# Two-layer transformer with compressed, selected and windowed attention over prompt and sample tokens

A Trainium2 kernel in raw Bass, and a series of changes to it. Each change is traced through the code, then its result is given.

The kernel runs `DEPTH` = 2 layers over 512 prompt rows and 32 sample rows, with `x` held in SBUF the whole time. The sync queue streams weights into the two slots of `WI` and `WO` and cache pages into `CR`; the Pool queue loads the parameters `PR` and stores caches and states. The Tensor engine multiplies and transposes into the eight banks of `PS`, the Scalar engine applies the activations, and the Vector engine does the elementwise steps and copies results out of PSUM. Each engine has its own program, and semaphores order them by running counts written as `at(l, per_layer, n)`. Some semaphores get opening increments, so that the first waits on a free buffer pass.

## The inputs

The reference program's inputs, by name, type and shape:

~~~text
x_prompt: float32 [1, 512, 1024]
x_sample: float32 [8, 4, 1024]
cache_kv_cmp: float32 [2, 160, 128, 2, 2, 64]
cache_kv_slc: float32 [2, 160, 128, 2, 2, 64]
state_kv_win: float32 [2, 8, 512, 2, 2, 64]
state_pool: float32 [2, 8, 15, 256]
page_table: int32 [8, 16]
ln_g: float32 [2, 3, 1024]
ln_b: float32 [2, 3, 1024]
ffn_w_in: float32 [2, 2, 1024, 5632]
ffn_w_out: float32 [2, 2, 2816, 1024]
w_in: float32 [2, 1024, 2072]
w_o: float32 [2, 1024, 1024]
cmp_pe: float32 [2, 2, 32, 64]
cmp_w1: float32 [2, 2, 32, 64, 64]
cmp_w2: float32 [2, 2, 64, 64]
gm_ln_g: float32 [2, 256]
gm_ln_b: float32 [2, 256]
gm_ws: float32 [2, 4, 128, 128]
gm_b: float32 [2, 4, 128]
pool_w: float32 [2, 4, 64, 64]
pool_scale: float32 [2, 256]
~~~

## The kernel

This version passes the check below. Parts that the changes do not touch are left out, as marked.

~~~python
import numpy as np
import concourse.bass as bass
from concourse import mybir
from contextlib import ExitStack
F32 = mybir.dt.float32
BF16 = mybir.dt.bfloat16
I32 = mybir.dt.int32
ACT = mybir.ActivationFunctionType
ALU = mybir.AluOpType
X = mybir.AxisListType.X
ds = bass.ds
P = 128
DEPTH, D, DFF = 2, 1024, 2816
TP, B, TS = 512, 8, 4
NS = B * TS
T = TP + NS
TH = T // 2
KD, KF = D // P, DFF // P
PAST, PAGE, NPG = 2048, 128, 16
HD, SCALE = 64, 64 ** -0.5
ALPHA = (2 * DEPTH) ** 0.25
EPS, NEG = 1e-5, -1e30
CW, NCH = 352, 6
PJW = CW * NCH
C_KV, C_GT, C_U, C_V, C_P = 512, 1280, 1304, 1560, 1816
NT = TP // P
ROWS = [P] * NT + [NS]
NW = 4
NC_S, NC_P = PAST // 16 - 1, TP // 16 - 1
NTOP = 13
WINS = (2, 4, 8, 16)
NWI, NWO, NCR = 50, 22, 18
CR_DMAS = 4 * NPG + 1 + 2 * 2 * NPG + 2 * 2 * NPG
CONST = {}
# ... lines 35 to 40 left out
NCONST = _at
PAR = {}
# ... lines 43 to 47 left out
NPAR = _at
def at(l, per_layer, n):
    return l * per_layer + n
def build(nc, x_in, wi, wo, cmp_t, slc_k, slc_v, win_k, win_v, win_rows, hist_rows, table, par, consts, tri,
          o_x, o_cmp_p, o_cmp_s, o_slc_p, o_slc_s, o_win_p, o_win_s, o_pool_p, o_pool_s, o_gv):
    ctx = ExitStack()
    sb = lambda n, s, d=F32: ctx.enter_context(nc.sbuf_tensor(n, s, d))
    sem = lambda n: ctx.enter_context(nc.semaphore(n))
    with ctx:
        x = sb("x", [P, KD, T])
        R = sb("R", [P, KD * T])
        WI = sb("WI", [P, 2, 16, P])
        WO = sb("WO", [P, 2, KF * P])
        H = sb("H", [P, KF * T])
        CR = sb("CR", [P, 2, 4096])
# ... lines 63 to 69 left out
        OT = sb("OT", [P, 3, 4, NS])
        Z = sb("Z", [P, 3264])
        C = sb("C", [P, NCONST])
        PR = sb("PR", [P, NPAR])
        TRI = sb("TRI", [P, 2, P], BF16)
# ... lines 75 to 77 left out
        PS = ctx.enter_context(nc.psum_tensor("PS", [P, 8, 512], F32))
# ... lines 79 to 101 left out
        def cst(n, rows=P):
            a, w = CONST[n]
            return C[0:rows, a:a + w]
        def prm(n, rows=P):
            a, w = PAR[n]
            return PR[0:rows, a:a + w]
# ... lines 108 to 143 left out
        waited = sem("waited")
        def own(eng):
            eng.sem_inc(waited, 1)
        NST = 14
        block = ctx.enter_context(nc.Block())
        @block.sync
        def _(sp):
            def load_wi(l, s, p):
                sp.wait_ge(wi_done, at(l, NWI, s + 1))
                sp.dma_start(WI[:, p, :, :], wi[ds(l * NWI + s, 1), :, :].rearrange("o p (k n) -> p (o k) n", k=16)
                             ).then_inc(wi_full[p], 16)
# ... lines 155 to 158 left out
            def ffn(l, bi, bo):
                with sp.Fori(0, KF // 2) as i:
                    for p in range(2):
                        load_wi(l, bi + 2 * i + p, p)
                with sp.Fori(0, KD // 2) as i:
                    for p in range(2):
                        load_wo(l, bo + 2 * i + p, p)
# ... lines 166 to 171 left out
            with sp.Fori(0, DEPTH) as l:
# ... lines 173 to 201 left out
                                             src[ds(l * 160 + page, 1), :, :].rearrange("o p n -> p (o n)")
                                             ).then_inc(cr_full[p], 16)
                with sp.Fori(0, 2) as i:
                    for p in range(2):
                        load_wi(l, KF + 2 + 2 * i + p, p)
                ffn(l, KF + 6, KD + NCH)
            sp.wait_ge(x_ready, 24 * DEPTH + 1)
            sp.dma_start(o_x, x[:, :, :]).then_inc(out_stored, 16)
            sp.wait_ge(out_stored, 16)
        @block.gpsimd
        def _(pool):
            nc.gpsimd.memset(Qblk[:, :, :, :, :], 0.0)
            nc.gpsimd.memset(gmv[:, :, :], 1.0)
            nc.gpsimd.memset(vc[:, :, :], 0.0)
            pool.drain().then_inc(set_up, 1)
            with pool.Fori(0, DEPTH) as l:
                pool.wait_ge(x_ready, at(l, 24, 1))
                own(pool)
                pool.dma_start(PR[:, :], par[ds(l, 1), :, :].rearrange("o p n -> p (o n)")).then_inc(par_loaded, 16)
                pool.wait_ge(pj_freed, at(l, 30, 30 + 5))
                own(pool)
                lw = lambda t, n: t[ds(l, 1)].rearrange(n)
                pool.dma_start(lw(o_pool_p, "o s n -> (o s) n"), pj[P - 15:P, NT - 1, C_P:C_P + 256]).then_inc(stored, 16)
                ops = lw(o_pool_s, "o b s n -> (o b) s n")
                pool.dma_start(ops[:, 0:11, :], lw(hist_rows, "o b s n -> (o b) s n")[:, 4:15, :]).then_inc(stored, 16)
                pool.dma_start(lw(o_pool_s, "o b s n -> (o b) s n")[:, 11:15, :],
                               pj[0:NS, NT, C_P:C_P + 256]).then_inc(stored, 16)
                ows = lw(o_win_s, "o b s n -> (o b) s n")
                pool.dma_start(ows[:, 0:508, :], lw(win_rows, "o b s n -> (o b) s n")[:, 4:512, :]).then_inc(stored, 16)
                pool.wait_ge(rope_ready, at(l, 5, 5))
                own(pool)
                for i, (op, os) in enumerate(((o_cmp_p, o_cmp_s), (o_slc_p, o_slc_s), (o_win_p, None))):
# ... lines 234 to 236 left out
                    if os is not None:
                        pool.dma_start(lw(os, "o s n -> (o s) n"), pj[0:NS, NT, c0:c0 + 256]).then_inc(stored, 16)
                    else:
                        pool.dma_start(ows[:, 508:512, :], pj[0:NS, NT, c0:c0 + 256]).then_inc(stored, 16)
                pool.wait_ge(gv_ready, at(l, 1, 1))
                own(pool)
                pool.dma_start(lw(o_gv, "o s n -> (o s) n"), pj[0:NS, NT, C_V:C_V + 256]).then_inc(stored, 16)
            pool.wait_ge(stored, 16 * 11 * DEPTH)
        @block.tensor
        def _(pe):
            def mm(out, lhsT, rhs, start, stop):
                return nc.tensor.matmul(out, lhsT, rhs, start=start, stop=stop, skip_group_check=True)
            def ffn_in(l, f, bi, x_at):
                pe.wait_ge(x_ready, at(l, 24, x_at + 1))
                own(pe)
                with pe.Fori(0, KF // 2) as i:
                    for p in range(2):
                        pe.wait_ge(wi_full[p], 16 * (at(l, NWI // 2, bi // 2 + 1) + i))
                        pe.wait_ge(gu_freed, at(l, 44, 22 * f + p + 1) + 2 * i)
                        for side in range(2):
                            for k in range(KD):
                                for a in range(2):
                                    last = mm(PS[:, 4 * p + 2 * side + a, 0:TH], WI[:, p, 8 * side + k, :],
                                              x[:, k, a * TH:(a + 1) * TH], k == 0, k == KD - 1)
                        last.then_inc(wi_done, 1)
            def ffn_out(l, f, bo, y0):
                pe.wait_ge(gu_freed, at(l, 44, 22 * (f + 1) + 2))
                own(pe)
                with pe.Fori(0, KD // 2) as i:
                    for p in range(2):
                        pe.wait_ge(wo_full[p], 16 * (at(l, NWO // 2, bo // 2 + 1) + i))
                        pe.wait_ge(y_added, at(l, 24, y0 + p + 1) + 2 * i)
                        for k in range(KF):
                            for a in range(2):
                                last = mm(PS[:, 2 * p + a, 0:TH], WO[:, p, k * P:(k + 1) * P],
                                          h[:, k, a * TH:(a + 1) * TH], k == 0, k == KF - 1)
                        last.then_inc(wo_done, 1)
            def ln_stats(l, s):
                pe.wait_ge(sums_ready, at(l, 3, s + 1))
                for i, src in enumerate((ysum, qsum)):
                    for a in range(2):
                        last = mm(PS[:, 4 + 2 * i + a, 0:TH], ones, src[:, a * TH:(a + 1) * TH], True, True)
                last.then_inc(stats_ready, 1)
            def project(l):
                pe.wait_ge(x_ready, at(l, 24, 8 + 1))
                own(pe)
                with pe.Fori(0, NCH // 2) as i:
                    for p in range(2):
                        pe.wait_ge(wo_full[p], 16 * (at(l, NWO // 2, KD // 2 + 1) + i))
                        for t in range(5):
                            pe.wait_ge(pj_freed, at(l, 30, 5 * p + t + 1) + 10 * i)
                            for k in range(KD):
                                last = mm(PS[0:ROWS[t], t, 0:CW], x[:, k, t * P:t * P + ROWS[t]],
                                          WO[:, p, k * CW:(k + 1) * CW], k == 0, k == KD - 1)
                            last.then_inc(pj_ready, 1)
                        pe.drain().then_inc(wo_done, 1)
            def rows_to_cols(l):
                pe.wait_ge(rope_ready, at(l, 5, 5))
                for u in range(10):
# ... lines 296 to 307 left out
                    elif u == 8:
                        for g in range(4):
                            last = nc.tensor.transpose(bank[:, g * NS:(g + 1) * NS], pj[0:NS, NT, g * P:(g + 1) * P],
                                                       ident[0:NS, 0:NS])
                    else:
                        for i in range(2):
                            last = nc.tensor.transpose(bank[:, i * NS:(i + 1) * NS],
                                                       pj[0:NS, NT, C_KV + 256 * (i + 1):C_KV + 256 * (i + 1) + P],
                                                       ident[0:NS, 0:NS])
                    last.then_inc(tr_ready, 1)
            def compress(l):
                def second(l, v, base, n, prompt=False):
                    c, hb = v % 2, hidb[:, 2 + v % 2, :, :]
                    pe.wait_ge(hid_ready, base + v + 2)
                    pe.wait_ge(kc_ready, base + v + 1)
                    own(pe)
                    if c == 0:
                        last = mm(PS[0:HD, 2, 0:2 * n], w2[:, 0, :], hb[:, :, 0:n], True, True)
                    else:
                        for kv in range(2):
                            last = mm(PS[0:n, 1, kv * HD:(kv + 1) * HD], hb[:, kv, 0:n], w2[:, 1, :], True, True)
                    last.then_inc(w2_ready, 1)
                pe.wait_ge(wi_full[0], 16 * at(l, NWI // 2, KF // 2 + 1))
                pe.wait_ge(par_loaded, 16 * at(l, 1, 1))
                pev = prm("pe").rearrange("p (c a j) -> p c a j", c=2, a=2)
                for c in range(2):
                    for a in range(2):
                        for j in range(8):
                            last = mm(PS[0:HD, 7, c:c + 1], w1[:, 8 * c + j, a * HD:(a + 1) * HD],
                                      pev[:, c, a, j:j + 1], (a, j) == (0, 0), (a, j) == (1, 7))
                last.then_inc(pe_ready, 1)
                with pe.Fori(0, B // 2) as i:
                    base = at(l, 18, 0) + 4 * i
                    for v in range(4):
                        p, c = v // 2, v % 2
                        if c == 0:
                            pe.wait_ge(cr_full[p], 16 * (at(l, CR_DMAS, NPG) + NPG * i))
                        pe.wait_ge(cm_freed, base + v + 1)
                        pages = CR[:, p, :].rearrange("p (g n) -> p g n", g=NPG)
                        for j in range(8):
                            o = c * P + j * 16
                            last = mm(PS[:, 3 + v % 2, 0:256], w1[:, 8 * c + j, :], pages[:, :, o:o + 16],
                                      j == 0, j == 7)
                        last.then_inc(cm_ready, 1)
                        if c == 1:
                            pe.drain().then_inc(cr_freed, 1)
                        if v:
                            second(l, v - 1, base, NC_S)
                    second(l, 3, base, NC_S)
                base = at(l, 18, 16)
                pe.wait_ge(tr_freed, at(l, 10, 10 + 2))
                for v in range(2):
                    pe.wait_ge(cm_freed, base + v + 1)
                    for kv in range(2):
                        for j in range(8):
                            last = mm(PS[:, 3 + v, kv * 32:kv * 32 + 32], w1[:, 8 * v + j, :],
                                      T9[:, v, kv, :].rearrange("p (n j) -> p n j", j=8)[:, :, j], j == 0, j == 7)
                    last.then_inc(cm_ready, 1)
                pe.drain().then_inc(wi_done, 1)
                for v in range(2):
                    second(l, v, base, NC_P)
            def sample_softmax_and_pv(l, s0, d0, state_pv, br):
                pe.wait_ge(sm_dve, at(l, 18, d0))
                for a in range(2):
# ... lines 372 to 380 left out
            def sample_attention(l):
# ... lines 382 to 404 left out
                pe.wait_ge(sm_dve, at(l, 18, 5))
                pe.wait_ge(wi_full[1], 16 * at(l, NWI // 2, KF // 2 + 1))
                for c in range(NPG):
                    last = mm(PS[:, 3 + c // 8, c % 8 * 64:c % 8 * 64 + 64], expand[:, c, :], R[0:32, 864:928],
# ... lines 409 to 471 left out
            def prompt_compressed(l):
# ... lines 473 to 480 left out
                for t in range(NT):
                    pe.wait_ge(cp_dve, at(l, 9, 1 + 2 * t))
                    for hh in range(8):
                        o = 512 + t * 248 + (hh % 2 * 4 + hh // 2) * NC_P
                        last = nc.tensor.transpose(PS[0:NC_P, 4 + hh // 4, hh % 4 * P:(hh % 4 + 1) * P],
                                                   R[:, o:o + NC_P], ident)
                    last.then_inc(cp_pe, 1)
                    pe.wait_ge(cp_dve, at(l, 9, 2 + 2 * t))
                    for hh in range(8):
                        kv = hh % 2
                        last = mm(PS[:, 6, hh * HD:(hh + 1) * HD], R[0:NC_P, 1536 + hh * P:1536 + (hh + 1) * P],
                                  vcp[0:NC_P, kv * HD:kv * HD + HD], hh == 0, True)
                    last.then_inc(cp_pe, 1)
            def prompt_attention(l):
                def unit(u):
                    g8, hh = u // 8, u % 8
                    return g8 // 2, g8 % 2, hh % 2, hh // 2
                def scores(u):
                    t, br, kv, g = unit(u)
                    n = (t + 1) * P
                    if u >= 3:
                        pe.wait_ge(p_ready, at(l, 64, u - 2))
                    r = slice(kv * HD, kv * HD + HD)
                    mm(PS[:, u % 3, 0:n], qT[r, g, t * P:(t + 1) * P], kT[r, br, 0:n], True, False)
                    mm(PS[:, u % 3, n - P:n], TRI[:, 1, :], TRI[:, 0, :], False, True).then_inc(sc_ready, 1)
                def turn(u):
                    t, br, kv, g = unit(u)
                    pe.wait_ge(p_ready, at(l, 64, u + 1))
                    if u >= 2:
                        pe.wait_ge(ptc_ready, at(l, 64, u - 1))
                    for c in range(t + 1):
                        last = nc.tensor.transpose(PS[:, 3 + u % 2, c * P:(c + 1) * P],
                                                   pbuf[:, u % 2, c * P:(c + 1) * P], ident)
                    last.then_inc(pt_ready, 1)
                def times_v(u):
                    t, br, kv, g = unit(u)
                    g8, hh = u // 8, u % 8
                    pe.wait_ge(ptc_ready, at(l, 64, u + 1))
                    if hh == 0 and g8 >= 2:
                        pe.wait_ge(o_freed, at(l, 8, g8 - 1))
                    c0 = C_KV + 256 * (br + 1) + P + kv * HD
                    for c in range(t + 1):
                        last = mm(PS[:, 5 + g8 % 2, hh * HD:(hh + 1) * HD], ptbuf[:, u % 2, c * P:(c + 1) * P],
                                  pj[:, c, c0:c0 + HD], hh == 0 and c == 0, c == t)
                    last.then_inc(pv_done, 1)
                pe.wait_ge(cp_dve, at(l, 9, 9))
                for u in range(64 + 2):
                    if u < 64:
                        scores(u)
                    if 1 <= u <= 64:
                        turn(u - 1)
                    if u >= 2:
                        times_v(u - 2)
# ... lines 534 to 543 left out
            def pooling(l):
# ... lines 545 to 548 left out
                for g in range(4):
# ... lines 550 to 552 left out
                    for t in range(NT):
                        z = pj[:, t, c0:c0 + HD]
                        if t == 0:
                            mm(PS[0:HD, 5, 0:16], z, band0[:, g, :], True, False)
                            mm(PS[0:HD, 5, 16:P], z, band[:, g, 16:P], False, False)
                        else:
                            mm(PS[0:HD, 5, t * P:(t + 1) * P], z, band[:, g, 0:P], False, False)
                            mm(PS[0:HD, 5, t * P:t * P + 15], pj[:, t - 1, c0:c0 + HD], band[:, g, P:P + 15],
                               False, t == NT - 1)
                    mm(PS[0:HD, 6, 0:NS], pj[0:NS, NT, c0:c0 + HD], bandn[:, g, :], True, False)
                    mm(PS[0:HD, 6, 0:NS], prm("hist", 120)[:, g * HD:(g + 1) * HD], bandh[:, g, :], False, True)\
                        .then_inc(pd_ready, 1)
                    pe.wait_ge(pd_done, at(l, 4, g + 1))
                    if g >= 1:
                        pe.wait_ge(pl_done, at(l, 4, g))
                        own(pe)
                    pw = prm("pw", HD).rearrange("p (g e) -> p g e", g=4)
                    if g == 0:
                        pe.wait_ge(gm_done, at(l, 5, 5))
                        own(pe)
                    for a in range(2):
                        last = mm(PS[0:HD, (7, 4)[a], 0:TH], pw[:, g, :], Z[0:HD, a * TH:(a + 1) * TH], True, True)
                    last.then_inc(pl_ready, 1)
            def turn_rows(l):
                for k in range(6):
                    if k >= 2:
                        pe.wait_ge(ct_done, at(l, 6, k - 1))
                    c0 = k * P if k < 4 else C_U + (k - 4) * P
                    for t in range(NT):
                        nc.tensor.transpose(PS[:, 2 * (k % 2), t * P:(t + 1) * P], pj[:, t, c0:c0 + P], ident)
                    nc.tensor.transpose(PS[:, 2 * (k % 2) + 1, 0:NS], pj[0:NS, NT, c0:c0 + P], ident[0:NS, 0:NS])\
                        .then_inc(ct_ready, 1)
            def mixer_out(l):
                pe.wait_ge(ct_done, at(l, 6, 6))
                pe.wait_ge(pl_done, at(l, 4, 4))
                own(pe)
                with pe.Fori(0, 2) as i:
                    for p in range(2):
                        pe.wait_ge(wi_full[p], 16 * (at(l, NWI // 2, (KF + 2) // 2 + 1) + i))
                        for q in range(2):
                            pe.wait_ge(y_added, at(l, 24, 8 + 2 * p + q + 1) + 4 * i)
                            for k in range(KD):
                                for a in range(2):
                                    last = mm(PS[:, 2 * q + a, 0:TH], WI[:, p, 8 * q + k, :],
                                              cat[:, k, a * TH:(a + 1) * TH], k == 0, k == KD - 1)
                            last.then_inc(y_ready, 1)
                        pe.drain().then_inc(wi_done, 1)
            pe.sem_inc(wi_done, 2)
            pe.sem_inc(w2_ready, 1)
            pe.sem_inc(wo_done, 2)
            pe.sem_inc(cr_freed, 2)
            pe.wait_ge(con_loaded, 32)
            pe.wait_ge(x_loaded, 16)
            pe.wait_ge(set_up, 1)
            own(pe)
            with pe.Fori(0, DEPTH) as l:
                ffn_in(l, 0, 0, 0)
                ffn_out(l, 0, 0, 0)
                ln_stats(l, 0)
                project(l)
                rows_to_cols(l)
# ... lines 614 to 627 left out
        def _(act):
            def af(out, in_, func, **kw):
                return nc.scalar.activation(out, in_, func, **kw)
            def ffn_in(l, f):
                with act.Fori(0, KF // 2) as i:
                    for p in range(2):
                        act.wait_ge(wi_done, at(l, NWI, (KF + 6) * f + p + 3) + 2 * i)
                        act.wait_ge(gu_freed, at(l, 44, 22 * f + p + 1) + 2 * i)
                        af(sil[:, p, :, :], PS[:, 4 * p:4 * p + 2, 0:TH], ACT.Silu).then_inc(sil_ready, 1)
            def squares(l, s):
                with act.Fori(0, KD) as k:
                    act.wait_ge(y_added, at(l, 24, 8 * s + 3) + k)
                    af(sq, x[:, ds(k, 1), :].rearrange("p o t -> p (o t)"), ACT.Square).then_inc(sq_ready, 1)
            def ln(l, s):
                act.wait_ge(var_ready, at(l, 3, s + 1))
                af(rs, rs, ACT.Sqrt, bias=cst("eps")).then_inc(std_ready, 1)
                act.wait_ge(par_loaded, 16 * at(l, 1, 1))
                for k in range(KD):
                    act.wait_ge(xn_ready, at(l, 24, 8 * s + k + 1))
                    af(x[:, k, :], x[:, k, :], ACT.Identity, bias=lnp[:, s, 1, k:k + 1],
                       scale=lnp[:, s, 0, k:k + 1]).then_inc(x_ready, 1)
            def project(l):
                with act.Fori(0, NCH // 2) as i:
                    for p in range(2):
                        for t in range(5):
                            r = ROWS[t]
                            act.wait_ge(pj_ready, at(l, 30, 5 * p + t + 1) + 10 * i)
                            af(pj[0:r, t, ds(2 * CW * i + CW * p, CW)], PS[0:r, t, 0:CW], ACT.Copy)\
                                .then_inc(pj_freed, 1)
                act.drain()
                for r, ts in ((P, slice(0, NT)), (NS, slice(NT, 5))):
                    af(pj[0:r, ts, C_GT:C_GT + 24], pj[0:r, ts, C_GT:C_GT + 24], ACT.Sigmoid)
                for r, ts in ((P, slice(0, NT)), (NS, slice(NT, 5))):
                    last = af(pj[0:r, ts, C_U:C_U + 512], pj[0:r, ts, C_U:C_U + 512], ACT.Gelu_apprx_tanh)
                last.then_inc(acts_done, 1)
            def compress(l):
                act.wait_ge(pe_ready, at(l, 1, 1))
                af(peb[:, :], PS[0:HD, 7, 0:2], ACT.Copy)
                act.drain()
                def gelu(base, v, n):
                    act.wait_ge(hp_ready, base + v + 1)
                    if v >= 2:
                        act.wait_ge(w2_ready, base + v)
                    af(hidb[:, 2 + v % 2, :, 0:n], hidb[:, 0, :, 0:n], ACT.Gelu_apprx_tanh,
                       bias=peb[:, v % 2:v % 2 + 1]).then_inc(hid_ready, 1)
                with act.Fori(0, B // 2) as i:
                    base = at(l, 18, 0) + 4 * i
                    for v in range(4):
                        if v < 2:
                            act.wait_ge(w2_ready, base + 1)
                        gelu(base, v, NC_S)
                base = at(l, 18, 16)
                act.wait_ge(w2_ready, base + 1)
                for v in range(2):
                    gelu(base, v, NC_P)
            def sample_attention(l):
                act.wait_ge(sm_toact, at(l, 4, 1))
                for a in range(2):
                    last = af(R[:, 256 + a * NC_S:256 + (a + 1) * NC_S], PS[:, 1, a * NC_S:(a + 1) * NC_S], ACT.Exp,
                              bias=s2[:, 2 + a:3 + a], scale=SCALE, accum_out=s2[:, 4 + a:5 + a])
                last.then_inc(sm_act, 1)
                act.wait_ge(sm_toact, at(l, 4, 2))
                af(R[:, 0:1024], R[:, 0:1024], ACT.Exp, scale=SCALE)
                af(snew, snew, ACT.Exp, scale=SCALE).then_inc(sm_act, 1)
                act.wait_ge(sm_toact, at(l, 4, 3))
                af(R[:, 0:4096], R[:, 0:4096], ACT.Exp, scale=SCALE)
                af(snew, snew, ACT.Exp, scale=SCALE).then_inc(sm_act, 1)
                act.wait_ge(sm_toact, at(l, 4, 4))
                af(R[:, 512:512 + 992], R[:, 512:512 + 992], ACT.Exp, scale=SCALE).then_inc(sm_act, 1)
            def prompt_attention(l):
                for u in range(64):
                    n = (u // 16 + 1) * P
                    act.wait_ge(nm_ready, at(l, 64, u + 1))
                    if u >= 2:
                        act.wait_ge(pt_ready, at(l, 64, u - 1))
                    af(pbuf[:, u % 2, 0:n], PS[:, u % 3, 0:n], ACT.Exp, bias=nmx[:, u:u + 1], scale=SCALE,
                       accum_out=den[:, u:u + 1]).then_inc(p_ready, 1)
            def pooling(l):
                for g in range(4):
                    act.wait_ge(pl_ready, at(l, 4, g + 1))
                    for a in range(2):
                        last = af(cat[g % 2 * HD:g % 2 * HD + HD, 6 + g // 2, a * TH:(a + 1) * TH],
                                  PS[0:HD, (7, 4)[a], 0:TH], ACT.Copy, scale=prm("ps", HD)[:, g:g + 1])
                    last.then_inc(pl_done, 1)
            act.sem_inc(hid_ready, 1)
            act.sem_inc(x_ready, 1)
            with act.Fori(0, DEPTH) as l:
                ffn_in(l, 0)
                squares(l, 0)
                ln(l, 0)
                project(l)
                act.wait_ge(gvar_ready, at(l, 1, 1))
# ... lines 720 to 731 left out
        def _(dve):
            V = nc.vector
            def settle():
                dve.drain()
            def tt(out, a, b, op):
                return V.tensor_tensor(out, a, b, op)
            def ffn_in(l, f):
                with dve.Fori(0, KF // 2) as i:
                    for p in range(2):
                        dve.wait_ge(sil_ready, at(l, 44, 22 * f + p + 1) + 2 * i)
                        V.scalar_tensor_tensor(h[:, ds(2 * i + p, 1), :].rearrange("p o (a t) -> p (o a) t", a=2),
                                               sil[:, p, :, :], 0.5, PS[:, 4 * p + 2:4 * p + 4, 0:TH],
                                               ALU.mult, ALU.mult).then_inc(gu_freed, 1)
            def add_y(l, s):
                V.memset(ysum, 0.0)
                V.memset(qsum, 0.0)
                settle()
                with dve.Fori(0, KD // 2) as i:
                    for p in range(2):
                        if s == 1:
                            dve.wait_ge(y_ready, at(l, KD, p + 1) + 2 * i)
                        else:
                            dve.wait_ge(wo_done, at(l, NWO, (KD + NCH) * (s // 2) + p + 3) + 2 * i)
                        xk = x[:, ds(2 * i + p, 1), :].rearrange("p o t -> p (o t)")
                        V.scalar_tensor_tensor(xk.rearrange("p (a t) -> p a t", a=2),
                                               xk.rearrange("p (a t) -> p a t", a=2), ALPHA,
                                               PS[:, 2 * p:2 * p + 2, 0:TH], ALU.mult, ALU.add)
                        dve.drain().then_inc(y_added, 1)
                        tt(ysum, ysum, xk, ALU.add)
                        dve.wait_ge(sq_ready, at(l, 24, 8 * s + p + 1) + 2 * i)
                        tt(qsum, qsum, sq, ALU.add)
                        settle()
                dve.sem_inc(sums_ready, 1)
            def ln(l, s):
                h2 = lambda a: a.rearrange("p (a t) -> p a t", a=2)
                dve.wait_ge(stats_ready, at(l, 3, s + 1))
                V.tensor_scalar(h2(mu), PS[:, 4:6, 0:TH], 1.0 / D, None, ALU.mult)
                settle()
                tt(rs, mu, mu, ALU.mult)
                settle()
                V.scalar_tensor_tensor(h2(rs), PS[:, 6:8, 0:TH], 1.0 / D, h2(rs), ALU.mult, ALU.subtract)\
                    .then_inc(var_ready, 1)
                dve.wait_ge(std_ready, at(l, 3, s + 1))
                V.reciprocal(rs, rs)
                for k in range(KD):
                    tt(x[:, k, :], x[:, k, :], mu, ALU.subtract)
                    settle()
                    tt(x[:, k, :], x[:, k, :], rs, ALU.mult).then_inc(xn_ready, 1)
            def rope(l):
                dve.wait_ge(pj_freed, at(l, 30, 30 + 5))
# ... lines 782 to 832 left out
            def rows_to_cols(l):
                for u in range(10):
# ... lines 835 to 846 left out
                    elif u == 8:
                        for kv in range(2):
                            s = slice(kv * HD, (kv + 1) * HD)
                            last = V.tensor_copy(Qblk[s, :, kv, :, :],
                                                 bank[s, 0:P].rearrange("p (g b t) -> p b t g", g=4, b=B))
                    else:
                        last = V.tensor_copy(knew[:, :, :], bank[:, 0:2 * NS].rearrange("p (a n) -> p a n", a=2))
                    last.then_inc(tr_freed, 1)
            def compress(l):
                def first(base, v, n, pages):
                    dve.wait_ge(cm_ready, base + v + 1)
                    dve.wait_ge(hid_ready, base + v + 1)
                    for half in range(2):
                        s = PS[half * HD:(half + 1) * HD, 3 + v % 2, 0:2 * n]
                        if pages:
                            for kv in range(2):
                                V.tensor_copy(hidb[:, half, kv, 0:n].rearrange("p (g n) -> p g n", g=NPG),
                                              s.rearrange("p (g h n) -> p h g n", g=NPG, h=2)[:, kv, :, :])
                        else:
                            V.tensor_copy(hidb[:, half, :, 0:n], s.rearrange("p (h n) -> p h n", h=2))
                    dve.drain().then_inc(cm_freed, 1)
                    tt(hidb[:, 0, :, 0:n - 1], hidb[:, 0, :, 0:n - 1], hidb[:, 1, :, 1:n], ALU.add)\
                        .then_inc(hp_ready, 1)
                def second(base, v, n, b):
                    dve.wait_ge(w2_ready, base + v + 2)
                    if v % 2 == 0:
                        for kv in range(2):
                            s = slice(kv * HD, (kv + 1) * HD)
                            out = kcTp[s, :] if b is None else kcT[s, ds(b, 1), :].rearrange("p o n -> p (o n)")
                            last = V.tensor_copy(out, PS[0:HD, 2, kv * n:(kv + 1) * n])
                    else:
                        out = vcp[0:n, :] if b is None else vc[0:n, ds(b, 1), :].rearrange("p o n -> p (o n)")
                        last = V.tensor_copy(out, PS[0:n, 1, 0:P])
                    last.then_inc(kc_ready, 1)
                with dve.Fori(0, B // 2) as i:
                    base = at(l, 18, 0) + 4 * i
                    for v in range(4):
                        first(base, v, P, True)
                        if v:
                            second(base, v - 1, NC_S, 2 * i + (v - 1) // 2)
                    second(base, 3, NC_S, 2 * i + 1)
                base = at(l, 18, 16)
                for v in range(2):
                    first(base, v, 32, False)
                for v in range(2):
                    second(base, v, NC_P, None)
            def take_out(br, scaled):
                for kv in range(2):
                    s = slice(kv * HD, (kv + 1) * HD)
# ... lines 896 to 931 left out
            def sample_attention(l):
# ... lines 933 to 936 left out
                settle()
                V.tensor_scalar(s2[:, 2:4], s2[:, 0:2], -SCALE, None, ALU.mult).then_inc(sm_toact, 1)
                dve.wait_ge(sm_act, at(l, 4, 1))
                V.reciprocal(s2[:, 6:8], s2[:, 4:6])
# ... lines 941 to 973 left out
                settle()
                V.tensor_scalar(sel[:, 1:31], cnt, NTOP - 0.5, None, ALU.is_lt).then_inc(sm_dve, 1)
                dve.wait_ge(sm_pe, at(l, 17, 5))
                V.tensor_copy(R[0:32, 864:928], PS[0:32, 1, 0:64]).then_inc(sm_dve, 1)
# ... lines 978 to 1020 left out
                dve.sem_inc(sm_dve, 3)
            def gate(r, t, br):
                return pj[0:r, t, C_GT:C_GT + 24].rearrange("p (h g b) -> p g h b", h=2, g=4)[:, :, :, br:br + 1]\
                    .to_broadcast([r, 4, 2, HD])
# ... lines 1025 to 1033 left out
            def prompt_compressed(l):
# ... lines 1035 to 1055 left out
                for t in range(NT):
                    s3 = R[:, 512 + t * 248:512 + (t + 1) * 248].rearrange("p (h n) -> p h n", h=8)
                    V.scalar_tensor_tensor(s3, cst("cadd")[:, t * 31:(t + 1) * 31].rearrange("p (o n) -> p o n", o=1)
                                           .to_broadcast([P, 8, NC_P]), -1.0, s3, ALU.is_ge, ALU.mult)
                settle()
                tt(sc, sc, mb(), ALU.mult).then_inc(cp_dve, 1)
                for t in range(NT):
                    dve.wait_ge(cp_pe, at(l, 9, 2 + 2 * t))
                    V.tensor_copy(R[0:NC_P, 1536:2560].rearrange("p (a n) -> p a n", a=2), PS[0:NC_P, 4:6, :])\
                        .then_inc(cp_dve, 1)
                    dve.wait_ge(cp_pe, at(l, 9, 3 + 2 * t))
                    tt(pj[:, t, 0:512].rearrange("p (g h d) -> p g h d", g=4, h=2),
                       PS[:, 6, :].rearrange("p (g h d) -> p g h d", g=4, h=2), gate(P, t, 0), ALU.mult)\
                        .then_inc(cp_dve, 1)
            def prompt_attention(l):
                def maxima(u):
                    n = (u // 16 + 1) * P
                    dve.wait_ge(sc_ready, at(l, 64, u + 1))
                    V.tensor_reduce(s2[:, u % 2:u % 2 + 1], PS[:, u % 3, 0:n], X, ALU.max)
                    settle()
                    V.tensor_scalar(nmx[:, u:u + 1], s2[:, u % 2:u % 2 + 1], -SCALE, None, ALU.mult)\
                        .then_inc(nm_ready, 1)
                def turned(u):
                    n = (u // 16 + 1) * P
                    dve.wait_ge(pt_ready, at(l, 64, u + 1))
                    if u >= 2:
                        dve.wait_ge(pv_done, at(l, 64, u - 1))
                    V.tensor_copy(ptbuf[:, u % 2, 0:n], PS[:, 3 + u % 2, 0:n]).then_inc(ptc_ready, 1)
                def merged(g8):
                    t, br = g8 // 2, g8 % 2
                    dve.wait_ge(pv_done, at(l, 64, 8 * g8 + 8))
                    V.reciprocal(w8, den[:, 8 * g8:8 * g8 + 8])
                    settle()
                    gt = pj[:, t, C_GT:C_GT + 24].rearrange("p (h g b) -> p g h b", h=2, g=4)[:, :, :, br + 1]
                    w42 = w8.rearrange("p (g h) -> p g h", g=4)
                    tt(w42, w42, gt, ALU.mult)
                    settle()
                    tmp = R[:, 0:512].rearrange("p (h d) -> p h d", h=8)
                    tt(tmp, PS[:, 5 + g8 % 2, :].rearrange("p (h d) -> p h d", h=8),
                       w8.rearrange("p (h o) -> p h o", o=1).to_broadcast([P, 8, HD]), ALU.mult)
                    settle()
                    tt(pj[:, t, 0:512], pj[:, t, 0:512], R[:, 0:512], ALU.add).then_inc(o_freed, 1)
                for u in range(64 + 2):
                    if u < 64:
                        maxima(u)
                    if 1 <= u <= 64:
                        turned(u - 1)
                    if u >= 2 and (u - 2) % 8 == 7:
                        merged((u - 2) // 8)
            def gating(l):
                for t in range(5):
# ... lines 1107 to 1113 left out
                    u = pj[0:r, t, C_U:C_U + 256]
                    tt(u, u, Z[0:r, 1088:1344], ALU.mult).then_inc(gm_done, 1)
                    settle()
            def pooling(l):
# ... lines 1118 to 1130 left out
            for s, n in ((gu_freed, 2), (y_added, 2), (pj_freed, 5), (tr_freed, 2), (cm_freed, 2), (kc_ready, 2),
                         (sk_freed, 2)):
                dve.sem_inc(s, n)
            dve.wait_ge(con_loaded, 32)
            dve.wait_ge(x_loaded, 16)
            dve.wait_ge(set_up, 1)
            own(dve)
            with dve.Fori(0, DEPTH) as l:
                ffn_in(l, 0)
                add_y(l, 0)
                ln(l, 0)
                rope(l)
                rows_to_cols(l)
# ... lines 1144 to 1148 left out
                gating(l)
                pooling(l)
                turn_rows(l)
                add_y(l, 1)
                ln(l, 1)
                dve.wait_ge(stored, 16 * at(l, 11, 11))
                own(dve)
                ffn_in(l, 1)
                add_y(l, 2)
                ln(l, 2)
def constants():
    f = np.float32
    c = np.zeros((P, NCONST), f)
    def put(n, a):
        o, w = CONST[n]
        a = np.asarray(a, f).reshape(a.shape[0], -1)
        c[:a.shape[0], o:o + w] = a
    p = np.arange(P)
# ... lines 1167 to 1193 left out
    put("idx", np.tile(np.arange(30), (P, 1)))
    put("eps", np.full((P, 1), EPS))
    return c
def kernel(**inputs):
# ... lines 1198 to 1202 left out
    L = DEPTH
    tok = np.concatenate([a["x_prompt"].reshape(TP, D), a["x_sample"].reshape(NS, D)])
    arr = {"x_in": tok.T.reshape(KD, P, T).transpose(1, 0, 2)}
    wi = np.zeros((L, NWI, P, 16, P), f)
    win = a["ffn_w_in"].reshape(L, 2, KD, P, 2, KF, P).transpose(0, 1, 5, 3, 4, 2, 6).reshape(L, 2, KF, P, 16, P)
    wi[:, 0:KF], wi[:, KF + 6:] = win[:, 0], win[:, 1]
    wi[:, KF] = a["cmp_w1"].reshape(L, 2, 2, 8, 2, HD, HD).transpose(0, 4, 5, 1, 3, 2, 6).reshape(L, P, 16, P)
    for b in range(32):
        wi[:, KF + 1, b, b // 2, b % 2 * 64:b % 2 * 64 + 64] = 1.0
    order = np.arange(D)
    order[:512] = np.arange(512).reshape(2, 4, HD).transpose(1, 0, 2).reshape(-1)
    wi[:, KF + 2:KF + 6] = a["w_o"][:, order].reshape(L, KD, P, 4, 2, P).transpose(0, 3, 2, 4, 1, 5).reshape(L, 4, P, 16, P)
    arr["wi"] = wi.reshape(L * NWI, P, 2048)
    wo = np.zeros((L, NWO, P, KF * P), f)
    wout = a["ffn_w_out"].reshape(L, 2, KF, P, KD, P).transpose(0, 1, 4, 3, 2, 5).reshape(L, 2, KD, P, KF * P)
    wo[:, 0:KD], wo[:, KD + NCH:] = wout[:, 0], wout[:, 1]
    wm = np.zeros((L, D, PJW), f)
    wm[:, :, :a["w_in"].shape[2]] = a["w_in"]
    wm[:, :, :512] = a["w_in"][:, :, order[:512]]
    wo[:, KD:KD + NCH] = wm.reshape(L, KD, P, NCH, CW).transpose(0, 3, 2, 1, 4).reshape(L, NCH, P, KF * P)
    arr["wo"] = wo.reshape(L * NWO, P, KF * P)
    npg = a["cache_kv_cmp"].shape[1]
    arr["cmp_t"] = a["cache_kv_cmp"].reshape(L, npg, 8, 8, 2, 2, 2, HD).transpose(0, 1, 4, 7, 5, 3, 6, 2)\
        .reshape(L * npg, P, 256)
    slc = a["cache_kv_slc"].reshape(L * npg, PAGE, 2, P)
    arr["slc_k"] = slc[:, :, 0].transpose(0, 2, 1)
    arr["slc_v"] = slc[:, :, 1]
    wst = a["state_kv_win"].reshape(L, B, 512, 2, P)
    arr["win_k"] = wst[:, :, :, 0].transpose(0, 3, 1, 2).reshape(L, P, 4096)
    arr["win_v"] = wst[:, :, :, 1].reshape(L, B * NW, P, P).transpose(0, 2, 1, 3).reshape(L, P, 4096)
# ... lines 1233 to 1236 left out
    def put(n, v):
        o, w = PAR[n]
        par[:, :v.shape[1], o:o + w] = v.reshape(L, v.shape[1], w)
# ... lines 1240 to 1247 left out
    put("gmbs", np.tile(a["gm_b"][:, :, :TS].transpose(0, 2, 1), (1, B, 1)))
# ... lines 1249 to 1262 left out
    for n, v in arr.items():
        v = np.ascontiguousarray(v)
        arrays[n + "_dram"] = v
        aps[n] = nc.dram_tensor(n + "_dram", v.shape, mybir.dt.from_np(v.dtype), kind="ExternalInput").ap()
    for n, s in outs.items():
        aps[n] = nc.dram_tensor(n + "_dram", s, F32, kind="ExternalOutput").ap()
# ... lines 1269 to 1277 left out
~~~

## The check

Each version is built for the chip and then run in the instruction-level simulator with its race detector on. The run must end, and the outputs must be finite and agree with the reference within bounds. A version can fail by a data race (a PSUM bank conflict among them), a semaphore race, a deadlock, NaN or inf, wrong values, a read of memory that it has not written, or a refusal by the build. The simulator fills memory that was never written with NaN and refuses most reads of bytes that still belong to an earlier tile.

## Change 1, to the kernel above

~~~diff
--- before.py
+++ after.py
@@ -205,7 +205,7 @@
                     for p in range(2):
                         load_wi(l, KF + 2 + 2 * i + p, p)
                 ffn(l, KF + 6, KD + NCH)
-            sp.wait_ge(x_ready, 24 * DEPTH + 1)
+            sp.wait_ge(x_ready, 24 * DEPTH)
             sp.dma_start(o_x, x[:, :, :]).then_inc(out_stored, 16)
             sp.wait_ge(out_stored, 16)
         @block.gpsimd
@@ -215,7 +215,7 @@
             nc.gpsimd.memset(vc[:, :, :], 0.0)
             pool.drain().then_inc(set_up, 1)
             with pool.Fori(0, DEPTH) as l:
-                pool.wait_ge(x_ready, at(l, 24, 1))
+                pool.wait_ge(x_ready, at(l, 24, 0))
                 own(pool)
                 pool.dma_start(PR[:, :], par[ds(l, 1), :, :].rearrange("o p n -> p (o n)")).then_inc(par_loaded, 16)
                 pool.wait_ge(pj_freed, at(l, 30, 30 + 5))
@@ -247,7 +247,7 @@
             def mm(out, lhsT, rhs, start, stop):
                 return nc.tensor.matmul(out, lhsT, rhs, start=start, stop=stop, skip_group_check=True)
             def ffn_in(l, f, bi, x_at):
-                pe.wait_ge(x_ready, at(l, 24, x_at + 1))
+                pe.wait_ge(x_ready, at(l, 24, x_at))
                 own(pe)
                 with pe.Fori(0, KF // 2) as i:
                     for p in range(2):
@@ -278,7 +278,7 @@
                         last = mm(PS[:, 4 + 2 * i + a, 0:TH], ones, src[:, a * TH:(a + 1) * TH], True, True)
                 last.then_inc(stats_ready, 1)
             def project(l):
-                pe.wait_ge(x_ready, at(l, 24, 8 + 1))
+                pe.wait_ge(x_ready, at(l, 24, 8))
                 own(pe)
                 with pe.Fori(0, NCH // 2) as i:
                     for p in range(2):
@@ -318,7 +318,7 @@
             def compress(l):
                 def second(l, v, base, n, prompt=False):
                     c, hb = v % 2, hidb[:, 2 + v % 2, :, :]
-                    pe.wait_ge(hid_ready, base + v + 2)
+                    pe.wait_ge(hid_ready, base + v + 1)
                     pe.wait_ge(kc_ready, base + v + 1)
                     own(pe)
                     if c == 0:
@@ -487,14 +487,14 @@
                     last.then_inc(cp_pe, 1)
                     pe.wait_ge(cp_dve, at(l, 9, 2 + 2 * t))
                     for hh in range(8):
-                        kv = hh % 2
+                        kv = hh // 4
                         last = mm(PS[:, 6, hh * HD:(hh + 1) * HD], R[0:NC_P, 1536 + hh * P:1536 + (hh + 1) * P],
                                   vcp[0:NC_P, kv * HD:kv * HD + HD], hh == 0, True)
                     last.then_inc(cp_pe, 1)
             def prompt_attention(l):
                 def unit(u):
                     g8, hh = u // 8, u % 8
-                    return g8 // 2, g8 % 2, hh % 2, hh // 2
+                    return g8 // 2, g8 % 2, hh // 4, hh % 4
                 def scores(u):
                     t, br, kv, g = unit(u)
                     n = (t + 1) * P
@@ -565,11 +565,9 @@
                     pe.wait_ge(pd_done, at(l, 4, g + 1))
                     if g >= 1:
                         pe.wait_ge(pl_done, at(l, 4, g))
-                        own(pe)
                     pw = prm("pw", HD).rearrange("p (g e) -> p g e", g=4)
                     if g == 0:
                         pe.wait_ge(gm_done, at(l, 5, 5))
-                        own(pe)
                     for a in range(2):
                         last = mm(PS[0:HD, (7, 4)[a], 0:TH], pw[:, g, :], Z[0:HD, a * TH:(a + 1) * TH], True, True)
                     last.then_inc(pl_ready, 1)
@@ -585,7 +583,6 @@
             def mixer_out(l):
                 pe.wait_ge(ct_done, at(l, 6, 6))
                 pe.wait_ge(pl_done, at(l, 4, 4))
-                own(pe)
                 with pe.Fori(0, 2) as i:
                     for p in range(2):
                         pe.wait_ge(wi_full[p], 16 * (at(l, NWI // 2, (KF + 2) // 2 + 1) + i))
@@ -598,13 +595,11 @@
                             last.then_inc(y_ready, 1)
                         pe.drain().then_inc(wi_done, 1)
             pe.sem_inc(wi_done, 2)
-            pe.sem_inc(w2_ready, 1)
             pe.sem_inc(wo_done, 2)
             pe.sem_inc(cr_freed, 2)
             pe.wait_ge(con_loaded, 32)
             pe.wait_ge(x_loaded, 16)
             pe.wait_ge(set_up, 1)
-            own(pe)
             with pe.Fori(0, DEPTH) as l:
                 ffn_in(l, 0, 0, 0)
                 ffn_out(l, 0, 0, 0)
@@ -666,18 +661,17 @@
                 act.drain()
                 def gelu(base, v, n):
                     act.wait_ge(hp_ready, base + v + 1)
-                    if v >= 2:
-                        act.wait_ge(w2_ready, base + v)
+                    act.wait_ge(w2_ready, base + v - 1) if v >= 2 else None
                     af(hidb[:, 2 + v % 2, :, 0:n], hidb[:, 0, :, 0:n], ACT.Gelu_apprx_tanh,
                        bias=peb[:, v % 2:v % 2 + 1]).then_inc(hid_ready, 1)
                 with act.Fori(0, B // 2) as i:
                     base = at(l, 18, 0) + 4 * i
                     for v in range(4):
                         if v < 2:
-                            act.wait_ge(w2_ready, base + 1)
+                            act.wait_ge(w2_ready, base)
                         gelu(base, v, NC_S)
                 base = at(l, 18, 16)
-                act.wait_ge(w2_ready, base + 1)
+                act.wait_ge(w2_ready, base)
                 for v in range(2):
                     gelu(base, v, NC_P)
             def sample_attention(l):
@@ -709,8 +703,6 @@
                         last = af(cat[g % 2 * HD:g % 2 * HD + HD, 6 + g // 2, a * TH:(a + 1) * TH],
                                   PS[0:HD, (7, 4)[a], 0:TH], ACT.Copy, scale=prm("ps", HD)[:, g:g + 1])
                     last.then_inc(pl_done, 1)
-            act.sem_inc(hid_ready, 1)
-            act.sem_inc(x_ready, 1)
             with act.Fori(0, DEPTH) as l:
                 ffn_in(l, 0)
                 squares(l, 0)
@@ -855,7 +847,7 @@
             def compress(l):
                 def first(base, v, n, pages):
                     dve.wait_ge(cm_ready, base + v + 1)
-                    dve.wait_ge(hid_ready, base + v + 1)
+                    dve.wait_ge(hid_ready, base + v)
                     for half in range(2):
                         s = PS[half * HD:(half + 1) * HD, 3 + v % 2, 0:2 * n]
                         if pages:
@@ -868,7 +860,7 @@
                     tt(hidb[:, 0, :, 0:n - 1], hidb[:, 0, :, 0:n - 1], hidb[:, 1, :, 1:n], ALU.add)\
                         .then_inc(hp_ready, 1)
                 def second(base, v, n, b):
-                    dve.wait_ge(w2_ready, base + v + 2)
+                    dve.wait_ge(w2_ready, base + v + 1)
                     if v % 2 == 0:
                         for kv in range(2):
                             s = slice(kv * HD, (kv + 1) * HD)
~~~

The change drops the opening increments of `x_ready`, `hid_ready` and `w2_ready`, lowers their waits by one, removes several `own(pe)` calls, and renumbers prompt heads as `hh // 4`, `hh % 4`. Two things are to be checked: whether each lowered wait still names the same producing instruction, and whether each prompt head's probabilities, values, gate and output columns all belong to one head.

`ln` adds eight to `x_ready`, 24 in a layer. `at(l, 24, 8)` in `project` needs the eight of `ln(l, 0)`; the old `8 + 1` needed those and the opening one. In `compress`, `gelu` number `v` now brings `hid_ready` to `base + v + 1`, which `second` waits for, and `w2_ready` at `base` means `base` finished `second` calls. The lowered waits name the same producers. A removed `own(pe)` did only `eng.sem_inc(waited, 1)`; the wait above it stays.

The host's `order` puts head `4 * kv + g` into column slot `2 * g + kv`, for `w_in` and `w_o` alike. `prompt_compressed` still transposes probability block `hh % 2 * 4 + hh // 2`, but now takes values of `kv = hh // 4`: slots 1, 3, 4 and 6 use the other group's values.

`unit` now computes head (`hh // 4`, `hh % 4`) in slot `hh`. `merged` still gates that slot as `"p (g h) -> p g h"` and adds it to column slot `hh` of `pj`. Only slots 0 and 7 agree, so the prompt rows come out wrong.

Verdict: it gives wrong values.

Result: the version gave wrong values.

~~~text
output 0 (1, 512, 1024): relative error 4.209e-02 (under 2e-2 is asked for); farthest at (0, 0, 150): -0.22830887138843536 for -1.1082464456558228
output 1 (8, 4, 1024): relative error 2.675e-05 (under 2e-2 is asked for); farthest at (7, 0, 892): -1.0495506525039673 for -1.0497660636901855
output 2 (2, 1, 512, 2, 2, 64): relative error 1.694e-02 (under 2e-2 is asked for); farthest at (1, 0, 0, 0, 1, 33): 0.4609537124633789 for -0.017490848898887634
output 3 (2, 8, 4, 2, 2, 64): relative error 2.014e-05 (under 2e-2 is asked for); farthest at (0, 2, 0, 0, 0, 33): -0.40672528743743896 for -0.4063682556152344
output 4 (2, 1, 512, 2, 2, 64): relative error 1.648e-02 (under 2e-2 is asked for); farthest at (1, 0, 0, 0, 1, 35): -0.14763443171977997 for 0.3427198529243469
[cut]
~~~

## Change 2, to the kernel above

~~~diff
--- before.py
+++ after.py
@@ -205,7 +205,7 @@
                     for p in range(2):
                         load_wi(l, KF + 2 + 2 * i + p, p)
                 ffn(l, KF + 6, KD + NCH)
-            sp.wait_ge(x_ready, 24 * DEPTH + 1)
+            sp.wait_ge(x_ready, 24 * DEPTH)
             sp.dma_start(o_x, x[:, :, :]).then_inc(out_stored, 16)
             sp.wait_ge(out_stored, 16)
         @block.gpsimd
@@ -215,7 +215,7 @@
             nc.gpsimd.memset(vc[:, :, :], 0.0)
             pool.drain().then_inc(set_up, 1)
             with pool.Fori(0, DEPTH) as l:
-                pool.wait_ge(x_ready, at(l, 24, 1))
+                pool.wait_ge(x_ready, at(l, 24, 0))
                 own(pool)
                 pool.dma_start(PR[:, :], par[ds(l, 1), :, :].rearrange("o p n -> p (o n)")).then_inc(par_loaded, 16)
                 pool.wait_ge(pj_freed, at(l, 30, 30 + 5))
@@ -247,7 +247,7 @@
             def mm(out, lhsT, rhs, start, stop):
                 return nc.tensor.matmul(out, lhsT, rhs, start=start, stop=stop, skip_group_check=True)
             def ffn_in(l, f, bi, x_at):
-                pe.wait_ge(x_ready, at(l, 24, x_at + 1))
+                pe.wait_ge(x_ready, at(l, 24, x_at))
                 own(pe)
                 with pe.Fori(0, KF // 2) as i:
                     for p in range(2):
@@ -278,7 +278,7 @@
                         last = mm(PS[:, 4 + 2 * i + a, 0:TH], ones, src[:, a * TH:(a + 1) * TH], True, True)
                 last.then_inc(stats_ready, 1)
             def project(l):
-                pe.wait_ge(x_ready, at(l, 24, 8 + 1))
+                pe.wait_ge(x_ready, at(l, 24, 8))
                 own(pe)
                 with pe.Fori(0, NCH // 2) as i:
                     for p in range(2):
@@ -318,7 +318,7 @@
             def compress(l):
                 def second(l, v, base, n, prompt=False):
                     c, hb = v % 2, hidb[:, 2 + v % 2, :, :]
-                    pe.wait_ge(hid_ready, base + v + 2)
+                    pe.wait_ge(hid_ready, base + v + 1)
                     pe.wait_ge(kc_ready, base + v + 1)
                     own(pe)
                     if c == 0:
@@ -598,7 +598,6 @@
                             last.then_inc(y_ready, 1)
                         pe.drain().then_inc(wi_done, 1)
             pe.sem_inc(wi_done, 2)
-            pe.sem_inc(w2_ready, 1)
             pe.sem_inc(wo_done, 2)
             pe.sem_inc(cr_freed, 2)
             pe.wait_ge(con_loaded, 32)
@@ -666,18 +665,17 @@
                 act.drain()
                 def gelu(base, v, n):
                     act.wait_ge(hp_ready, base + v + 1)
-                    if v >= 2:
-                        act.wait_ge(w2_ready, base + v)
+                    act.wait_ge(w2_ready, base + v - 1) if v >= 2 else None
                     af(hidb[:, 2 + v % 2, :, 0:n], hidb[:, 0, :, 0:n], ACT.Gelu_apprx_tanh,
                        bias=peb[:, v % 2:v % 2 + 1]).then_inc(hid_ready, 1)
                 with act.Fori(0, B // 2) as i:
                     base = at(l, 18, 0) + 4 * i
                     for v in range(4):
                         if v < 2:
-                            act.wait_ge(w2_ready, base + 1)
+                            act.wait_ge(w2_ready, base)
                         gelu(base, v, NC_S)
                 base = at(l, 18, 16)
-                act.wait_ge(w2_ready, base + 1)
+                act.wait_ge(w2_ready, base)
                 for v in range(2):
                     gelu(base, v, NC_P)
             def sample_attention(l):
@@ -709,8 +707,6 @@
                         last = af(cat[g % 2 * HD:g % 2 * HD + HD, 6 + g // 2, a * TH:(a + 1) * TH],
                                   PS[0:HD, (7, 4)[a], 0:TH], ACT.Copy, scale=prm("ps", HD)[:, g:g + 1])
                     last.then_inc(pl_done, 1)
-            act.sem_inc(hid_ready, 1)
-            act.sem_inc(x_ready, 1)
             with act.Fori(0, DEPTH) as l:
                 ffn_in(l, 0)
                 squares(l, 0)
@@ -855,7 +851,7 @@
             def compress(l):
                 def first(base, v, n, pages):
                     dve.wait_ge(cm_ready, base + v + 1)
-                    dve.wait_ge(hid_ready, base + v + 1)
+                    dve.wait_ge(hid_ready, base + v)
                     for half in range(2):
                         s = PS[half * HD:(half + 1) * HD, 3 + v % 2, 0:2 * n]
                         if pages:
@@ -868,7 +864,7 @@
                     tt(hidb[:, 0, :, 0:n - 1], hidb[:, 0, :, 0:n - 1], hidb[:, 1, :, 1:n], ALU.add)\
                         .then_inc(hp_ready, 1)
                 def second(base, v, n, b):
-                    dve.wait_ge(w2_ready, base + v + 2)
+                    dve.wait_ge(w2_ready, base + v + 1)
                     if v % 2 == 0:
                         for kv in range(2):
                             s = slice(kv * HD, (kv + 1) * HD)
~~~

The change drops the opening increments of `x_ready`, `hid_ready` and `w2_ready` and lowers by one the waits that counted them. Two things are to be checked: whether every wait on `hid_ready` and `w2_ready` in `compress` still names the same producing instruction on all three engines, and whether the `x_ready` waits still hold each load of `PR` and each read of `x` until `ln` has finished.

`gelu` adds one to `hid_ready`, 16 times in the loop and twice for the prompt, 18 a layer. With no opening one, `gelu` number `v` ends at `base + v + 1`, which the Tensor engine's `second` waits for. The Vector engine's `first` waits for `base + v`, so for `gelu` `v - 1`, which read `hidb[:, 0]` before `first` overwrites it. `second` brings `w2_ready` to `base + v + 1`, and the Vector engine's copy waits for that. For `v >= 2` the Scalar engine waits for `base + v - 1`: `second(v - 2)`, the reader of the same slot `2 + v % 2`. For `v < 2` and the prompt, `base` covers every earlier `second`.

Three `ln` calls add eight each to `x_ready`, 24 a layer. The Pool queue waits for 0 at its first load of `PR` and for 24 at `l = 1`, after the last activation of `ln(0, 2)`. At `l = 0` the first `ffn_in` passes at 0, behind `pe.wait_ge(x_loaded, 16)`. `project` needs all eight of `ln(l, 0)`. The final store needs 48, all of both layers.

Verdict: it passes the check.

Result: the version passed the check.

## Change 3, to the kernel above

~~~diff
--- before.py
+++ after.py
@@ -674,10 +674,10 @@
                     base = at(l, 18, 0) + 4 * i
                     for v in range(4):
                         if v < 2:
-                            act.wait_ge(w2_ready, base + 1)
+                            act.wait_ge(w2_ready, base)
                         gelu(base, v, NC_S)
                 base = at(l, 18, 16)
-                act.wait_ge(w2_ready, base + 1)
+                act.wait_ge(w2_ready, base)
                 for v in range(2):
                     gelu(base, v, NC_P)
             def sample_attention(l):
~~~

The change lowers by one the two `w2_ready` waits that the Scalar engine makes in `compress` before `gelu`, and leaves the opening increment of `w2_ready` in place. Two things are to be checked: whether `gelu` at `v = 1` writes `hidb[:, 3]` only after the previous round's last `second` has read it, and whether the prompt's two `gelu` calls are ordered likewise after the loop.

With the opening increment, `w2_ready` at `base` shows only `base - 1` finished `second` calls, so the Scalar engine's own wait leaves the previous round's `second(3)`, a reader of `hidb[:, 3]`, unproved. The Vector engine's `second(base, 3, ...)` waits for its round's `base + v + 2`, that is `base + 5`, one above the next round's base: all earlier `second` calls, this one included. That wait stands in front of the next round's `first(base, 0, ...)` and `first(base, 1, ...)`. `gelu` at `v = 1` starts with `act.wait_ge(hp_ready, base + v + 1)`, the increment of that `first` at `v = 1`. So the read precedes the write through the Vector engine.

For the prompt, `base` is `at(l, 18, 16)`. The loop's last Vector-engine `second` waits for `at(l, 18, 12) + 5`, which is `at(l, 18, 17)`: the opening one and every loop `second`. Both prompt `first` calls come after it, and both `gelu` calls wait for their `hp_ready`. Between layers, the prompt's `second(base, 1, ...)` waits for `at(l, 18, 19)`, which covers all 18 of that layer.

Verdict: it passes the check.

Result: the version passed the check.

## Change 4, on top of change 2

~~~diff
--- before.py
+++ after.py
@@ -1060,8 +1060,8 @@
                     V.tensor_copy(R[0:NC_P, 1536:2560].rearrange("p (a n) -> p a n", a=2), PS[0:NC_P, 4:6, :])\
                         .then_inc(cp_dve, 1)
                     dve.wait_ge(cp_pe, at(l, 9, 3 + 2 * t))
-                    tt(pj[:, t, 0:512].rearrange("p (g h d) -> p g h d", g=4, h=2),
-                       PS[:, 6, :].rearrange("p (g h d) -> p g h d", g=4, h=2), gate(P, t, 0), ALU.mult)\
+                    tt(pj[:, t, 0:512].rearrange("p (h g d) -> p h g d", h=2, g=4),
+                       PS[:, 6, :].rearrange("p (h g d) -> p h g d", h=2, g=4), gate(P, t, 0), ALU.mult)\
                         .then_inc(cp_dve, 1)
             def prompt_attention(l):
                 def maxima(u):
@@ -1082,9 +1082,8 @@
                     dve.wait_ge(pv_done, at(l, 64, 8 * g8 + 8))
                     V.reciprocal(w8, den[:, 8 * g8:8 * g8 + 8])
                     settle()
-                    gt = pj[:, t, C_GT:C_GT + 24].rearrange("p (h g b) -> p g h b", h=2, g=4)[:, :, :, br + 1]
-                    w42 = w8.rearrange("p (g h) -> p g h", g=4)
-                    tt(w42, w42, gt, ALU.mult)
+                    gt = pj[:, t, C_GT:C_GT + 24].rearrange("p (h b) -> p h b", b=3)[:, :, br + 1]
+                    tt(w8, w8, gt, ALU.mult)
                     settle()
                     tmp = R[:, 0:512].rearrange("p (h d) -> p h d", h=8)
                     tt(tmp, PS[:, 5 + g8 % 2, :].rearrange("p (h d) -> p h d", h=8),
@@ -1130,7 +1129,6 @@
             dve.wait_ge(con_loaded, 32)
             dve.wait_ge(x_loaded, 16)
             dve.wait_ge(set_up, 1)
-            own(dve)
             with dve.Fori(0, DEPTH) as l:
                 ffn_in(l, 0)
                 add_y(l, 0)
@@ -1148,7 +1146,6 @@
                 add_y(l, 1)
                 ln(l, 1)
                 dve.wait_ge(stored, 16 * at(l, 11, 11))
-                own(dve)
                 ffn_in(l, 1)
                 add_y(l, 2)
                 ln(l, 2)
@@ -1205,16 +1202,13 @@
     wi[:, KF] = a["cmp_w1"].reshape(L, 2, 2, 8, 2, HD, HD).transpose(0, 4, 5, 1, 3, 2, 6).reshape(L, P, 16, P)
     for b in range(32):
         wi[:, KF + 1, b, b // 2, b % 2 * 64:b % 2 * 64 + 64] = 1.0
-    order = np.arange(D)
-    order[:512] = np.arange(512).reshape(2, 4, HD).transpose(1, 0, 2).reshape(-1)
-    wi[:, KF + 2:KF + 6] = a["w_o"][:, order].reshape(L, KD, P, 4, 2, P).transpose(0, 3, 2, 4, 1, 5).reshape(L, 4, P, 16, P)
+    wi[:, KF + 2:KF + 6] = a["w_o"].reshape(L, KD, P, 4, 2, P).transpose(0, 3, 2, 4, 1, 5).reshape(L, 4, P, 16, P)
     arr["wi"] = wi.reshape(L * NWI, P, 2048)
     wo = np.zeros((L, NWO, P, KF * P), f)
     wout = a["ffn_w_out"].reshape(L, 2, KF, P, KD, P).transpose(0, 1, 4, 3, 2, 5).reshape(L, 2, KD, P, KF * P)
     wo[:, 0:KD], wo[:, KD + NCH:] = wout[:, 0], wout[:, 1]
     wm = np.zeros((L, D, PJW), f)
     wm[:, :, :a["w_in"].shape[2]] = a["w_in"]
-    wm[:, :, :512] = a["w_in"][:, :, order[:512]]
     wo[:, KD:KD + NCH] = wm.reshape(L, KD, P, NCH, CW).transpose(0, 3, 2, 1, 4).reshape(L, NCH, P, KF * P)
     arr["wo"] = wo.reshape(L * NWO, P, KF * P)
     npg = a["cache_kv_cmp"].shape[1]
~~~

The change takes the `order` permutation out of the host's `w_in` and `w_o` packing, regroups heads in two Vector-engine gating steps, and removes two `own(dve)` calls. Two things are to be checked: whether the view that `gate` returns matches the regrouped operands in shape and head, and whether the query columns of `pj` are in the head order that `Qblk`, `unit` and `prompt_compressed` assume.

`gate` returns dimensions `[r, 4, 2, HD]`, indexed `g` then `h`; the regrouped operands are `[P, 2, 4, HD]`. Each covers eight slots of 64 elements, and the operands run through their columns in storage order. Slot `hh` therefore still meets the gate of `h = hh % 2`, `g = hh // 2`, which in the `"p (h g b)"` layout is head `hh % 2 * 4 + hh // 2`. `merged` now gives slot `hh` the gate of head `hh`. The two steps agree only at slots 0 and 7.

Without `order`, `wm` leaves head `hh` in slot `hh` of `pj`, and by `reshape(2, 4, HD)` its key group is `hh // 4`. `Qblk` is still filled from rows `slice(kv * HD, (kv + 1) * HD)` of 128-column block `g`, so slot `2 * g + kv` is treated as group `kv`. `unit` and `prompt_compressed` also use `hh % 2`. Heads 1, 3, 4 and 6 meet the other group's keys or values, in sample and prompt alike. `w_o`, now unpermuted, takes each slot as head `hh`. Removing `own(dve)` moves no data; the outputs are wrong.

Verdict: it gives wrong values.

Result: the version gave wrong values.

~~~text
output 0 (1, 512, 1024): relative error 4.526e-02 (under 2e-2 is asked for); farthest at (0, 0, 150): -0.25590890645980835 for -1.1082464456558228
output 1 (8, 4, 1024): relative error 4.433e-01 (under 2e-2 is asked for); farthest at (7, 2, 12): -0.17812520265579224 for 1.8826242685317993
output 2 (2, 1, 512, 2, 2, 64): relative error 1.868e-02 (under 2e-2 is asked for); farthest at (1, 0, 0, 1, 1, 12): -0.5725983381271362 for -1.0867445468902588
output 3 (2, 8, 4, 2, 2, 64): relative error 2.244e-01 (under 2e-2 is asked for); farthest at (1, 1, 0, 0, 0, 50): -1.7022007703781128 for -0.23336902260780334
output 4 (2, 1, 512, 2, 2, 64): relative error 1.879e-02 (under 2e-2 is asked for); farthest at (1, 0, 0, 1, 0, 4): 0.7047794461250305 for 1.1252344846725464
[cut]
~~~

## Change 5, to the kernel above

~~~diff
--- before.py
+++ after.py
@@ -318,7 +318,7 @@
             def compress(l):
                 def second(l, v, base, n, prompt=False):
                     c, hb = v % 2, hidb[:, 2 + v % 2, :, :]
-                    pe.wait_ge(hid_ready, base + v + 2)
+                    pe.wait_ge(hid_ready, base + v + 1)
                     pe.wait_ge(kc_ready, base + v + 1)
                     own(pe)
                     if c == 0:
@@ -598,7 +598,6 @@
                             last.then_inc(y_ready, 1)
                         pe.drain().then_inc(wi_done, 1)
             pe.sem_inc(wi_done, 2)
-            pe.sem_inc(w2_ready, 1)
             pe.sem_inc(wo_done, 2)
             pe.sem_inc(cr_freed, 2)
             pe.wait_ge(con_loaded, 32)
~~~

The change lowers by one the Tensor engine's `hid_ready` wait in `second` and removes its opening increment of `w2_ready`, leaving the other engines' waits and the opening increment of `hid_ready` unchanged. Two things are to be checked: whether `second` reads `hidb` only after the matching `gelu` has written it, and whether `w2_ready` can reach every count that `gelu` and the Vector engine's `second` wait for.

The Scalar engine still opens with `act.sem_inc(hid_ready, 1)`, so `gelu` number `v` brings `hid_ready` to `base + v + 2`. `second` now waits for `base + v + 1`, which is the `gelu` before. In layer 0, round 0, `second(l, 0, base, NC_S)` needs 1, which the opening increment gives, and `kc_ready` at 1, which the Vector engine's opening 2 gives. Its matmul reads `hidb[:, 2, :, 0:127]`.

The Scalar engine meanwhile waits at `act.wait_ge(w2_ready, base + 1)`, so for 1. With the opening increment gone, the first one comes from `last.then_inc(w2_ready, 1)` in that same `second`. `gelu` at `v = 0`, which fills `hidb[:, 2]`, therefore must follow the read, and the read finds memory never written.

`w2_ready` also falls short: layer 0 gives 18, but the Vector engine's prompt `second` at `v = 1` waits for `16 + 1 + 2`, 19. The nineteenth lies in layer 1, behind an `x_ready` wait for 25 that needs the Vector engine's later `ln` calls. That circle would close only at the end of `compress`; the read of `hidb` comes in its first round.

Verdict: it reads memory that it has not written, or goes out of bounds.

Result: the version read memory that it had not written, or went out of bounds.

~~~text
RuntimeError: Attempt to read data for sbuf tensor hidb (id: 18) accessed memory that's uninitialized
~~~
